# A change to a kernel

A Trainium2 kernel in Tile. Each change is traced through the code before it is run; then its result is given, and at the end why.

## The inputs

From the reference program:

~~~python
D_MODEL = 1024
BATCH = 1
SEQ = 256
DEPTH = 2
MIX_W = D_MODEL // 4
N_BRANCH = 4
CHUNK = 64
EPS = 1e-6
ROPE_BASE = 10000.0
CONV_K = 4
RET_HEADS = 4
RET_DK = MIX_W // RET_HEADS
RET_DV = MIX_W // RET_HEADS
SSD_HEADS = 4
SSD_P = MIX_W // SSD_HEADS
SSD_N = 128
SSD_GROUPS = 2
SSD_CONV_CH = MIX_W + 2 * SSD_GROUPS * SSD_N
GLA_HEADS = 4
GLA_DK = MIX_W // (2 * GLA_HEADS)
GLA_DV = MIX_W // GLA_HEADS
GLA_RANK = 16
GLA_TAU = 16.0
ML_HEADS = 4
ML_DK = MIX_W // ML_HEADS
ML_DV = MIX_W // ML_HEADS
D_FF = 2816
N_EXPERTS = 8
TOP_K = 2
EXPERT_FF = 2816
IN_SIZES = (
    MIX_W, MIX_W, MIX_W, MIX_W,
    MIX_W, SSD_CONV_CH, SSD_HEADS,
    GLA_HEADS * GLA_DK, GLA_HEADS * GLA_DK, MIX_W, MIX_W, GLA_RANK,
    2 * MIX_W, MIX_W, MIX_W, ML_HEADS, ML_HEADS,
    N_BRANCH * D_MODEL,
)
IN_COLS = sum(IN_SIZES)
MIX_WIDTH = D_MODEL
ATTN_WIDTH = MIX_WIDTH // 2
POOL_WIDTH = MIX_WIDTH - ATTN_WIDTH
HEAD_DIM = 64
N_HEADS = ATTN_WIDTH // HEAD_DIM
N_KV_HEADS = 2
def setup_inputs(seed=0):
    out = dict(first_inputs(seed))
    for name, value in second_inputs(seed + 1).items():
        if name != "x":
            out[name + "_2"] = value
    return out
def setup_inputs(seed=0):
    import zlib
    import numpy as np
    out = dict(_drawn_inputs(seed))
    spreads = {}
    factors = {'ret_norm_g': 7.205,
     'ssd_conv_b': 3.326,
     'ssd_norm_g': 4.197,
     'gla_b_alpha': 3.688,
     'gla_norm_g': 4.197,
     'ml_conv_b': 4.495,
     'ml_b_i': 64.0,
     'ml_norm_g': 8.0,
     'ffn_norm_g': 2.792,
     'b_in_2': 4.612,
     'g_pre_mix_2': 3.868,
     'g_post_mix_2': 4.072,
     'g_pre_ffn_2': 3.47,
     'g_post_ffn_2': 4.366}
    for name, (base, spread) in spreads.items():
        noise = np.random.default_rng([zlib.crc32(name.encode()), seed]).standard_normal(out[name].shape)
        drawn = base * np.exp(spread * noise) if base else spread * noise
        out[name] = jnp.asarray(drawn.astype(out[name].dtype))
    for name, factor in factors.items():
        out[name] = (out[name] * factor).astype(out[name].dtype)
    return out
~~~

## The kernel

This version passes the check below. Parts that the changes do not touch are left out, as marked.

~~~python
import math
import numpy as np
import concourse.bass as bass
import concourse.tile as tile
from concourse import mybir
F32 = mybir.dt.float32
F32R = mybir.dt.float32r
I32 = mybir.dt.int32
U32 = mybir.dt.uint32
AF = mybir.ActivationFunctionType
ALU = mybir.AluOpType
PSUM = bass.MemoryType.PSUM
AX = mybir.AxisListType
P = 128
T = 256
D = 1024
KD = D // P
FF = 2816
NF = FF // P
NE = 8
CAP = 128
EPS = 1e-6
NEG = -1.0e30
_SIZES = [("rq", 256), ("rk", 256), ("rv", 256), ("rg", 256), ("sz", 256), ("sx", 256), ("sb", 256), ("sc", 256),
          ("sdt", 4), ("gq", 128), ("gk", 128), ("gv", 256), ("gr", 256), ("ga", 16), ("mqkq", 256), ("mqkk", 256),
          ("mv", 256), ("mo", 256), ("mi", 4), ("mf", 4), ("gate", 4096)]
_OFF = {}
# ... lines 28 to 31 left out
WIN_ORDER = ["mqkq", "mqkk", "sx", "sb", "sc", "sz", "gr", "rg", "small|gq", "gk", "gv", "mv", "rq", "rk", "rv", "mo"]
SD_ROW, SI_ROW, SF_ROW, GA_ROW = 0, 32, 64, 96
class Layout:
    def __init__(self):
        self.at, self.n = {}, 0
    def add(self, name, n):
        self.at[name] = (self.n, n)
        self.n += n
def par_layout():
    p = Layout()
    for l in range(2):
        for n, w in (("mixg", 8), ("ffng", 8), ("sconvw", 24), ("sconvb", 6), ("mconvw", 16), ("mconvb", 4), ("retg", 2),
                     ("ssdg", 2), ("glag", 2), ("mlg", 2), ("glab", 1), ("ssdd", 2), ("sbias", 1), ("alog", 1), ("walpha", 128)):
            p.add(f"{n}{l}", w)
    p.add("fing", 8)
    p.add("adab", 96)
    p.add("router", 64)
    return p
def par2_layout():
    p = Layout()
    for l in range(2):
        for n, w in (("bin", 10), ("gprem", 8), ("gpostm", 8), ("gpref", 8), ("gpostf", 8),
                     ("pscale", 4), ("sinks", 8)):
            p.add(f"{n}2{l}", w)
    return p
def cst_layout():
    c = Layout()
    for n, w in (("bones", 128), ("perm", 128), ("cos", 256), ("sin", 256), ("cmask", 128),
                 ("lmask", 448), ("hm", 4), ("sgn", 1), ("fmask", 1)):
        c.add(n, w)
    return c
def cst2_layout():
    c = Layout()
    for n, w in (("perm2", 128), ("wmask", 384), ("rc", 64), ("inv", 1), ("invs", 1), ("triu", 128), ("iota", 256),
                 ("before", 64)):
        c.add(n, w)
    return c
PAR, PAR2, CST, CST2 = par_layout(), par2_layout(), cst_layout(), cst2_layout()
LEVELS = (64, 32, 16, 8, 4, 2, 1)
def constants():
    c = np.zeros((P, CST.n), np.float32)
    def put(name, a, arr=c, lay=CST):
        o, n = lay.at[name]
        arr[:, o:o + n] = np.asarray(a, np.float64).reshape(P, n).astype(np.float32)
# ... lines 76 to 131 left out
    def cols(v):
        v = np.ascontiguousarray(v).reshape(-1, P)
        return v.T
    par, par2 = (np.zeros((P, q.n), np.float32) for q in (PAR, PAR2))
    def put(name, a, rows=slice(0, P)):
        arr, lay = (par, PAR) if name in PAR.at else (par2, PAR2)
        o, n = lay.at[name]
        arr[rows, o:o + n] = np.asarray(a).reshape(-1, n)
# ... lines 140 to 172 left out
    def kcols(w, width=256):
        return w.reshape(KD, P, -1, width).transpose(2, 1, 0, 3).reshape(-1, P, KD * width)
    def krows(w, nk=2):
        return w.reshape(-1, nk, P, D).transpose(0, 2, 1, 3).reshape(-1, P, nk * D)
    for l in range(2):
        w = i["w_in"][l]
        def c(n):
            return w[:, _OFF[n][0]:_OFF[n][0] + _OFF[n][1]]
        small = np.zeros((D, P), np.float32)
# ... lines 182 to 189 left out
        w2 = i["w_in_2"][l]
# ... lines 191 to 199 left out
    def mcols(w):
        a = w[:, :, :2560].reshape(NE, 2, 4, P, 5, 512).transpose(0, 4, 1, 3, 2, 5).reshape(NE, 10, P, 2048)
        b = w[:, :, 2560:].reshape(NE, 8, P, 256).transpose(0, 2, 1, 3).reshape(NE, 1, P, 2048)
        return np.concatenate([a, b], 1).reshape(NE * 11, P, 2048)
# ... lines 204 to 206 left out
class Prog:
    def __init__(self, tc, a, out, stop=None):
        self.tc, self.nc, self.a, self.out, self.stop = tc, tc.nc, a, out, stop
        self.n = 0
        self.set, self.loaded, self.tabled, self.holds = None, None, [], []
    def tile(self, pool, shape, tag, dt=F32, bufs=None):
        self.n += 1
        return pool.tile(list(shape), dt, tag=tag, name=f"{tag}_{self.n}", bufs=bufs)
    def w(self, shape, tag, dt=F32, bufs=2):
        return self.tile(self.work, shape, tag, dt, bufs)
    def par(self, name, j=0, n=1, rows=slice(0, P)):
        lay, t = (PAR, self.par_t) if name in PAR.at else (PAR2, self.par2_t)
        o = lay.at[name][0] + j
        return t[rows, o:o + n]
    def cst(self, name):
        o, n = CST.at[name]
        return self.cst_t[:, o:o + n]
    def cst2(self, name):
        o, n = CST2.at[name]
        return self.cst2_t[:, o:o + n]
    def after(self, later, earlier):
        self.tc.add_manual_dep(later.ins, earlier.ins.name,
                               mybir.DependencyInfo(mybir.DependencyClass.NoSync, mybir.DependencyReason.DATA),
                               reason="activation tables in order")
    SETS = {"nle": "natural_log_exp_and_others", "silu": "silu_and_others", "sig": "sigmoid_and_others"}
    def group(self, name):
        if self.set == name:
            return
        self.set = name
        p = self.nc.scalar.preload_act_table_set(self.SETS[name])
        for i in self.tabled:
            self.after(p, i)
        if self.loaded is not None and not self.tabled:
            self.after(p, self.loaded)
        self.loaded, self.tabled = p, []
    def act(self, out, in_, func, **kw):
        i = self.nc.scalar.activation(out, in_, func, **kw)
        if func not in (AF.Copy, AF.Identity, AF.Square, AF.Abs):
            self.after(i, self.loaded)
            self.tabled.append(i)
        return i
# ... lines 248 to 262 left out
    def in_order(self):
        return self.tc.manual_schedule(engines={self.nc.vector.engine, self.nc.scalar.engine})
    def stt(self, out, a, s, b, op0, op1):
        return self.nc.vector.scalar_tensor_tensor(out, a, s, b, op0, op1)
    def mul(self, out, a, b):
        return self.nc.vector.tensor_tensor(out, a, b, ALU.mult)
    def add(self, out, a, b):
        return self.nc.vector.tensor_tensor(out, a, b, ALU.add)
    def sub(self, out, a, b):
        return self.nc.vector.tensor_tensor(out, a, b, ALU.subtract)
    def split(self, hi, lo, src):
        return self.nc.scalar.copy(hi, src), self.sub(lo, src, hi.bitcast(F32))
    def mm3(self, out, lh, ll, rh, rl, start, stop):
        m = self.nc.tensor.matmul
        i = m(out, lh, rh, start=start, stop=False, skip_group_check=True)
        m(out, lh, rl, start=False, stop=False, skip_group_check=True)
        m(out, ll, rh, start=False, stop=stop, skip_group_check=True)
        return i
    def ps(self, tag):
        return self.tile(self.psum, [P, 512], tag, bufs=self.banks[tag])
    def slot(self, tag, n, dt=F32, where=None):
        base, more = self.BASE[tag], self.more.get(tag, 0)
        if where is None:
            i = self.turn.get(tag, 0)
            self.turn[tag] = (i + 1) % (base + more)
            where = "base" if i < base else "more"
        if where == "base":
            return self.tile(self.ring, [P, n], tag, dt, base)
        return self.w([P, n], tag + "x", dt, more)
    def chunk(self, src, n=2048, where=None, cuts=1, spare=None):
        raw = self.slot("raw", 2048, where=where)
        for j in range(0, n, n // cuts):
# ... lines 295 to 309 left out
    def ahead(self, cuts=1):
        self.first = [self.chunk(q, where="base", cuts=cuts) for q in self.next]
    def kmajor(self, halves, width):
        out = []
        for hi, lo in halves:
            h, l = (t.rearrange("p (k c) -> p k c", c=width) for t in (hi, lo))
            out += [(h[:, k], l[:, k]) for k in range(hi.shape[-1] // width)]
        return out
    def wmode(self, ps, ws, xh, xl, ncol=2, start=True, stop=True):
        for k, (wh, wl) in enumerate(ws):
            for c in range(ncol):
                cs = slice(c * P, (c + 1) * P)
                self.mm3(ps[:, c * T:(c + 1) * T], wh[:, cs], wl[:, cs], xh[:, k], xl[:, k],
                         start and k == 0 and c == 0, stop and k == len(ws) - 1)
    def tmode(self, ps, ws, xh, xl):
        for k, (wh, wl) in enumerate(ws):
            for b in range(2):
                ts = slice(b * P, (b + 1) * P)
                self.mm3(ps[:, b * T:(b + 1) * T], xh[:, k, ts], xl[:, k, ts], wh, wl, k == 0 and b == 0, k == len(ws) - 1)
    def small(self, shape, tag, bufs=2):
        return self.tile(self.pers, shape, tag, F32, bufs)
    def square_sums(self, n, scale=None, tag="mm", add=None):
        s = self.small([P, 512], "sqs")
        ps = self.ps(tag)
# ... lines 334 to 349 left out
    def rsqrt(self, ms, scale, eps=None):
        r = self.w([P, 512], "t2", bufs=self.TB) if ms.shape[-1] == 512 else self.small([P, T], "rstd")
        self.act(r, ms, AF.Ln, scale=scale, bias=self.eps)
        self.act(r, r, AF.Exp, scale=-0.5)
        return r
    def pair(self, dp):
        return self.x[:, 2 * dp:2 * dp + 2].rearrange("p k t -> p (k t)")
    def half(self, banks, k):
        return banks[k // 2][:, k % 2 * T:k % 2 * T + T]
    def begin(self, g, shift=None, fin=None, alias=False):
        nc = self.nc
        W = T if shift is None else T + 2
# ... lines 362 to 403 left out
            def final():
                for k in range(KD):
                    self.stt(self.x[:, k], self.x[:, k], fin(k), r1, ALU.mult, ALU.mult)
            return r, out, final
        return r, out
    def places(self, tags, W):
        if W == T:
            ps = self.ps(tags[0])
            return [ps[:, c * T:c * T + T] for c in range(2)]
        return [self.ps(t)[:, :W] for t in tags]
    def raw_step(self, out, ws, k):
        g, shift, hi, lo = self.un
        wh, wl = ws[k]
        dp, j = divmod(k, 2)
        return [self.mm3(out[c], wh[:, c * P:c * P + P], wl[:, c * P:c * P + P], hi[dp][:, j], lo[dp][:, j],
                         k == 0 and (c == 0 or shift is not None), k == KD - 1) for c in range(2)]
    def raw(self, chunk, *tags):
        out = self.places(tags, T if self.un[1] is None else T + 2)
        ws = self.kmajor(chunk, 256)
        for k in range(KD):
            self.raw_step(out, ws, k)
        return out
    def settle(self, r, urgent=None):
        g, shift = self.un[:2]
        hh = self.tile(self.pers, [P, KD, T], "hh", F32R, 1)
        hl = self.tile(self.pers, [P, KD, T], "hl", F32R, 1)
        hs = []
        def scaled(dp):
            hs.append(self.small([P, 2, T], "xg", 3))
            for j in range(2):
                k = 2 * dp + j
                self.stt(hs[dp][:, j], self.x[:, k], g(k), r, ALU.mult, ALU.mult)
# ... lines 436 to 451 left out
    def rstd_of(self, pieces, scale):
        ps = self.ps("sm")
        for n, x in enumerate(pieces):
            sq = self.small([P, 2, T], "xg", 3).rearrange("p k t -> p (k t)")
            self.act(sq[:, :T], x, AF.Square)
            self.nc.tensor.matmul(ps[:, :T], self.ones, sq[:, :T], start=n == 0, stop=n == len(pieces) - 1)
        return self.rsqrt(ps[:, :T], scale)
    def conv(self, ps, wname, bname, j0, pad, r=None):
# ... lines 460 to 474 left out
    def scores(self, h, k, q, ps):
        r, t = slice(64 * (h % 2), 64 * (h % 2) + 64), h // 2
        m = self.nc.tensor.matmul
        m(ps[:, 0:256], k[r, t, 0:128], q[r, t, :], start=True, stop=True)
        m(ps[:, 256:384], k[r, t, 128:256], q[r, t, 128:256], start=True, stop=True)
    def values(self, po, h, v, s, tile=None, vs=None):
        t, r = (h // 2, slice(64 * (h % 2), 64 * (h % 2) + 64)) if tile is None else tile
        vs = slice(64 * h, 64 * h + 64) if vs is None else vs
        m = self.nc.tensor.matmul
        m(po[r, t * T:(t + 1) * T], v[:, 0, vs], s[:, 0:256], start=t == 0, stop=False, skip_group_check=True)
        m(po[r, t * T + 128:(t + 1) * T], v[:, 1, vs], s[:, 256:384], start=False, stop=True, skip_group_check=True)
    def row(self, src, r, ps):
        self.nc.tensor.matmul(ps, self.ident[:, r:r + 1].to_broadcast([P, P]), src, start=True, stop=True)
    def seg(self, rows, r, colT, h):
        ps = self.ps("sm")
        self.row(rows, r + h, ps[:, :T])
        e = self.w([P, 384], "seg", bufs=2)
        c = self.w([P, 2, P], "segd", bufs=2)
        for b in range(2):
            self.stt(c[:, b], ps[:, b * P:(b + 1) * P], colT[:, b, r + h:r + h + 1], self.cst("cmask"), ALU.add, ALU.min)
        self.act(e.rearrange("p (b i) -> p b i", b=3)[:, 0::2], c, AF.Exp)
        self.act(e[:, 128:256], ps[:, 128:256], AF.Exp, bias=colT[:, 2, r + h:r + h + 1])
        return e
    def headnorm(self, o, g, gate, extra=None):
        nc = self.nc
        sq = self.w([P, 512], "t2", bufs=self.TB)
        self.act(sq, o, AF.Square)
        ps = self.ps("sm")
# ... lines 503 to 518 left out
    def ysplit(self, y):
        yh = self.w([P, 2, T], "yh", F32R, bufs=2)
        yl = self.w([P, 2, T], "yl", F32R, bufs=2)
        self.split(yh.rearrange("p c t -> p (c t)"), yl.rearrange("p c t -> p (c t)"), y)
        return yh, yl
    def gla(self, sm, gq, gk, l):
        nc = self.nc
        ps = self.ps("sm")
# ... lines 527 to 553 left out
        ps = self.ps("sm")
# ... lines 555 to 569 left out
            ps = self.ps("sm")
# ... lines 571 to 585 left out
            ps = self.ps("sm")
# ... lines 587 to 591 left out
    def mixers(self, l):
# ... lines 593 to 597 left out
        def chunk(n):
            if n == "gk":
                return self.chunk(self.a[f"wgk{l}"][0], 1024)
            return self.chunk(self.a[f"win{l}"][names.index(n)])
        def wps(n):
            ps = self.ps("mm")
            self.wmode(ps, self.kmajor(chunk(n), 256), hh, hl)
            return ps
        def new(tag="u", bufs=None):
            return self.w([P, 2, T], tag, bufs=bufs or self.UB)
        def flat(t):
            return t.rearrange("p c t -> p (c t)")
# ... lines 610 to 621 left out
        ps = wps("small|gq")
        sm, gq, gk = self.w([P, T], "sml", bufs=1), self.w([P, T], "gqs", bufs=1), self.w([P, T], "gks", bufs=1)
# ... lines 624 to 657 left out
        pt = self.ps("sm")
# ... lines 659 to 684 left out
        po = self.ps("sm")
# ... lines 686 to 695 left out
            ps = self.ps("sm")
            self.scores(h, mk, mq, ps)
            self.stt(s[:, h], ps[:, :384], 0.125, e, ALU.mult, ALU.mult)
        po, pd, pe = self.ps("sm"), self.ps("sm"), self.ps("sm")
# ... lines 700 to 712 left out
        pt = self.ps("sm")
# ... lines 714 to 719 left out
            ps = self.ps("sm")
# ... lines 721 to 726 left out
        po = self.ps("sm")
# ... lines 728 to 742 left out
            p2 = self.ps("sm")
# ... lines 744 to 758 left out
            ps = self.ps("sm")
# ... lines 760 to 762 left out
        po = self.ps("sm")
# ... lines 764 to 799 left out
        mh = self.tile(self.pers, [P, KD, T], "hh", F32R, 1)
        ml = self.tile(self.pers, [P, KD, T], "hl", F32R, 1)
# ... lines 802 to 813 left out
        self.tail = lambda k: self.add(self.x[:, k], self.x[:, k], self.half(pss, k))
    def ffn(self, w1, w3, w2, begun, shifted=False, filler=0):
        r, out = begun
        acc = []
        nfp = NF // 2
        def second(f, gh, gl, where=None):
            ws = self.kmajor(self.chunk(w2[f], where=where), 1024)
            if f == nfp - 1:
                self.ahead()
            for dp in range(4):
                if f == 0:
                    acc.append(self.ps("mm"))
                self.wmode(acc[dp], [(a[:, dp * 256:dp * 256 + 256], b[:, dp * 256:dp * 256 + 256]) for a, b in ws], gh, gl,
                           start=f == 0, stop=f == nfp - 1)
        before = None
        for f in range(nfp):
# ... lines 830 to 833 left out
            pp = []
            for q, w in enumerate((w1, w3)):
                if f < 2:
                    t = self.w([P, 2, T], "t2", bufs=self.TB)
# ... lines 838 to 844 left out
                    ps = self.ps("sm")
# ... lines 846 to 858 left out
            urgent = self.split(gh.rearrange("p c t -> p (c t)"), gl.rearrange("p c t -> p (c t)"), u)
            if before is not None:
                second(*before)
            before = (f, gh, gl)
            if f == 1:
                self.wait(self.act(self.cact, self.cact, AF.Silu), late=True)
            if f:
                self.modulate(filler * f // (nfp - 1) - filler * (f - 1) // (nfp - 1))
        second(*before, where="more")
        return acc
    def ffn0(self, filler):
        self.group("nle")
        begun = self.begin(lambda k: self.par("ffng0", k))
        self.group("silu")
        acc = self.ffn(self.a["ffn1"], self.a["ffn3"], self.a["ffn2"], begun, filler=filler)
        self.tail = lambda k: self.add(self.x[:, k], self.x[:, k], self.half(acc, k))
    def route(self, ps, rcol):
        nc = self.nc
        def new(n=NE, bufs=1):
            self.n += 1
            return self.w([P, 2, n], f"r{self.n}", bufs=bufs)
        m = nc.tensor.matmul
        lg, sel, gate, rank, n, tmp = (new() for _ in range(6))
        nc.vector.tensor_copy(lg.rearrange("p b e -> p (b e)"), ps[:, :2 * NE])
        gt, eq = (self.w([P, 2, NE, NE], q, bufs=1) for q in ("gt", "eq"))
        mine, other = lg[:, :, :, None].to_broadcast([P, 2, NE, NE]), lg[:, :, None, :].to_broadcast([P, 2, NE, NE])
        nc.vector.tensor_tensor(eq, other, mine, ALU.is_equal)
        self.mul(eq, eq, self.cst2("before").rearrange("p (i j) -> p i j", i=NE)[:, None].to_broadcast([P, 2, NE, NE]))
        nc.vector.tensor_tensor(gt, other, mine, ALU.is_gt)
        self.add(gt, gt, eq)
        nc.vector.tensor_reduce(n, gt, AX.X, ALU.add)
        nc.vector.tensor_scalar(sel, n, 1.5, None, ALU.is_lt)
        ps = self.ps("sm")
        m(ps[:, 0:8], self.cst2("triu"), sel[:, 0], start=True, stop=True, skip_group_check=True)
        m(ps[:, 8:16], self.cst2("triu"), sel[:, 1], start=False, stop=False, skip_group_check=True)
        m(ps[:, 8:16], self.ones, sel[:, 0], start=False, stop=True, skip_group_check=True)
        nc.vector.tensor_copy(rank.rearrange("p b e -> p (b e)"), ps[:, :16])
        def rest():
            oh = [new(), new()]
            first = [new(1), new(1)]
            nc.vector.tensor_scalar(oh[0], n, 0.5, None, ALU.is_lt)
            self.sub(oh[1], sel, oh[0])
            for j in range(2):
                self.mul(tmp, oh[j], lg)
                nc.vector.tensor_reduce(first[j], tmp, AX.X, ALU.add)
            e, r = new(1), new(1)
            self.sub(e, first[1], first[0])
            self.mul(e, e, rcol[:, :, None])
            self.act(e, e, AF.Exp)
            nc.vector.tensor_scalar(r, e, 1.0, None, ALU.add)
            nc.vector.reciprocal(r, r)
            self.mul(e, e, r)
            self.mul(gate, oh[0], r.to_broadcast([P, 2, NE]))
            self.mul(tmp, oh[1], e.to_broadcast([P, 2, NE]))
            self.add(gate, gate, tmp)
            m(ps[:, 16:24], self.ones, sel[:, 0], start=False, stop=False, skip_group_check=True)
            m(ps[:, 16:24], self.ones, sel[:, 1], start=False, stop=True, skip_group_check=True)
            cnt = self.w([P, 1], "cnt", bufs=1)
            nc.vector.tensor_reduce(cnt, ps[:, 16:24], AX.X, ALU.max)
            return cnt
        return sel, gate, rank, rest
    def gather(self, sel, gate, rank, iota, meanwhile=None):
        nc = self.nc
        m = nc.tensor.matmul
        G = self.w([P, 2, CAP], "G", F32R, 2)
        Gg = self.w([P, 2, CAP], "Gg", F32, 2)
        for b in range(2):
            i = nc.vector.tensor_scalar(G[:, b], iota, rank[:, b], sel[:, b], ALU.is_equal, ALU.mult)
        if meanwhile is not None:
            self.holds = [(6, (self.sorted, i))]
            meanwhile()
        xh = self.w([P, KD, CAP], "xgh", F32R, 2)
        xl = self.w([P, KD, CAP], "xgl", F32R, 2)
        for q in range(2):
            for src, dst, eng in ((self.hth, xh, nc.scalar.copy), (self.htl, xl, nc.vector.tensor_copy)):
                ps = self.ps("sm")
                for k in range(4):
                    for b in range(2):
                        c = (4 * q + k) * P
                        m(ps[:, k * P:(k + 1) * P], src[:, b, c:c + P], G[:, b], start=k == 0 and b == 0, stop=b == 1,
                          skip_group_check=True)
                eng(dst[:, 4 * q:4 * q + 4], ps.rearrange("p (k s) -> p k s", k=4))
        for b in range(2):
            nc.vector.tensor_scalar(Gg[:, b], iota, rank[:, b], gate[:, b], ALU.is_equal, ALU.mult)
        pt = self.ps("sm")
        for b in range(2):
            nc.tensor.transpose(pt[:, b * P:(b + 1) * P], Gg[:, b], self.ident)
        for b in range(2):
            m(pt[:, T:T + 1], G[:, b].bitcast(F32), self.rcol[:, b:b + 1], start=b == 0, stop=b == 1, skip_group_check=True)
        st = self.w([P, T + 1], "St", bufs=2)
        nc.scalar.copy(st, pt[:, :T + 1])
        return xh, xl, st
    def width(self, f):
        return 512 if f < 5 else 256
    def up(self, cx, f, w1, w3, where=None, here=None):
        xh, xl, st = cx
        width = self.width(f)
        pp = []
        for n, w in enumerate((w1, w3)):
            ps = self.ps("mm")
            for j in range(2 if f < 5 else 1):
                ws = self.kmajor(here[j] if here is not None and n == 0 else self.chunk(w(2 * f + j), where=where), width)
                for k, (a, b) in enumerate(ws):
                    kk = 4 * j + k
                    self.mm3(ps[:, :width], xh[:, kk], xl[:, kk], a, b, kk == 0, kk == KD - 1)
            pp.append(ps)
        rs = st[:, T:T + 1]
        u = self.w([P, 512], "mu", bufs=2)
        self.act(u[:, :width], pp[0][:, :width], AF.Silu, scale=rs)
        self.stt(u[:, :width], pp[1][:, :width], rs, u[:, :width], ALU.mult, ALU.mult)
        return u
    def down(self, py, f, u, w2, where=None):
        nc = self.nc
        width = self.width(f)
        nk = width // P
        pt = self.ps("sm")
        for k in range(nk):
            nc.tensor.transpose(pt[:, k * P:(k + 1) * P], u[:, k * P:(k + 1) * P], self.ident)
        gh = self.w([P, 512], "mgh", F32R, 2)
        gl = self.w([P, 512], "mgl", F32R, 2)
        self.split(gh[:, :width], gl[:, :width], pt[:, :width])
        for j in range(nk // 2):
            ws = self.kmajor(self.chunk(w2(2 * f + j), where=where), 1024)
            for k, (a, b) in enumerate(ws):
                c = slice((2 * j + k) * P, (2 * j + k + 1) * P)
                for n in range(2):
                    ns = slice(512 * n, 512 * n + 512)
                    self.mm3(py[n], gh[:, c], gl[:, c], a[:, ns], b[:, ns], f == 0 and j == 0 and k == 0,
                             f == 5 and j == nk // 2 - 1 and k == 1)
    def scatter(self, cx, py):
        y = self.w([P, D], "my", bufs=2)
        for n in range(2):
            self.nc.scalar.copy(y[:, 512 * n:512 * n + 512], py[n])
        for dp in range(4):
            ps = self.ps("mm")
            for c in range(2):
                self.nc.tensor.matmul(ps[:, c * T:(c + 1) * T], y[:, (2 * dp + c) * P:(2 * dp + c + 1) * P], cx[2][:, :T],
                                      start=True, stop=True)
            self.add(self.pair(dp), self.pair(dp), ps)
    def moe(self):
        nc = self.nc
        m = nc.tensor.matmul
        self.group("nle")
        self.hth, self.htl = (self.tile(self.pers, [P, KD, T], n, F32R, 1).rearrange("p (b k) t -> p b (k t)", b=2) for n in ("hh", "hl"))
        pl = self.ps("sm")
        s = self.small([P, 512], "sqs")
        wr = self.w([P, KD, NE], "wr", bufs=1)
        self.mul(wr, self.par("router", 0, KD * NE).rearrange("p (k e) -> p k e", k=KD),
                 self.par("ffng1", 0, KD)[:, :, None].to_broadcast([P, KD, NE]))
        for dp in range(4):
            for j in range(2):
                self.tail(2 * dp + j)
            hf = self.w([P, 2, T], "hfm", bufs=2)
            pt = self.ps("sm")
            for j in range(2):
                k = 2 * dp + j
                self.act(hf[:, j], self.x[:, k], AF.Copy, scale=self.par("ffng1", k))
                for b in range(2):
                    c = slice(b * P, b * P + P)
                    m(pl[:, b * NE:(b + 1) * NE], self.x[:, k, c], wr[:, k], start=k == 0 and b == 0, stop=k == KD - 1,
                      skip_group_check=True)
                    nc.tensor.transpose(pt[:, (2 * b + j) * P:(2 * b + j + 1) * P], hf[:, j, c], self.ident)
            sq = s if dp == 0 else self.small([P, 2, T], "xg", 3).rearrange("p k t -> p (k t)")
            self.act(sq, self.pair(dp), AF.Square)
            if dp > 0:
                nc.gpsimd.tensor_tensor(s, s, sq, ALU.add)
            self.sorted, _ = self.split(*(t[:, :, dp * 2 * P:(dp + 1) * 2 * P] for t in (self.hth, self.htl)),
                                        pt.rearrange("p (b c) -> p b c", b=2))
        ps = self.ps("sm")
        for b in range(2):
            for j in range(2):
                m(ps[:, b:b + 1], s[:, j * T + b * P:j * T + b * P + P], self.ones[:, 0:1], start=b == 0 and j == 0, stop=j == 1,
                  skip_group_check=True)
        self.rcol = self.w([P, 2], "rcol", bufs=1)
        self.act(self.rcol, ps[:, :2], AF.Ln, scale=1.0 / D, bias=self.eps)
        self.act(self.rcol, self.rcol, AF.Exp, scale=-0.5)
        sel, gate, rank, rest = self.route(pl, self.rcol)
        iota = self.cst2("iota")
        most = self.w([P, 1], "most", I32, 1)
        def meanwhile():
            nc.vector.tensor_copy(most, rest())
            self.group("silu")
        lists = self.tc.dram_tile([NE, P, 6], F32, name="lists")
        def args(e, j):
            return (t[:, :, e:e + 1] for t in (sel, gate, rank))
        def w(name, e):
            return lambda j: self.a[name][11 * e + j]
        before, cx = None, self.gather(*args(0, 0), iota[:, :CAP], meanwhile)
        for e in range(NE):
            py = None
            for f in range(6):
                u = self.up(cx, f, w("moe1", e), w("moe3", e), here=self.first if e == 0 and f == 0 else None)
                if f == 4:
                    follow = None if e == NE - 1 else self.gather(*args(e + 1, 0), iota[:, :CAP])
                if before is not None:
                    self.down(*before[:4])
                    if before[1] == 5:
                        self.scatter(before[4], before[0])
                if f == 0:
                    py = [self.ps("sm") for _ in range(2)]
                before = (py, f, u, w("moe2", e), cx)
            if e == 0:
                packed = self.w([P, NE, 6], "packed", bufs=1)
                for n, t in enumerate((sel, gate, rank)):
                    nc.vector.tensor_copy(packed[:, :, 2 * n:2 * n + 2], t.rearrange("p b e -> p e b"))
                nc.sync.dma_start(lists.rearrange("e p c -> p e c"), packed)
                self.group("silu")
                self.cossin = self.rotary_tables()
            cx = follow
        self.ahead()
        self.down(*before[:4], where="more")
        self.scatter(before[4], before[0])
        with self.tc.If(nc.values_load(most[0:1, 0:1], min_val=0, max_val=T) > CAP):
            with self.tc.For_i(0, NE, 1) as e:
                mine = self.w([P, 3, 2, 1], "mine", bufs=1)
                nc.sync.dma_start(mine.rearrange("p n b o -> p (n b o)"), lists[bass.ds(e, 1)].rearrange("e p c -> p (e c)"))
                w1, w3, w2 = (lambda j, w=w: self.a[w][bass.ds(e * 11 + j, 1)].rearrange("e p c -> p (e c)")
                              for w in ("moe1", "moe3", "moe2"))
                cx = self.gather(mine[:, 0], mine[:, 1], mine[:, 2], iota[:, CAP:2 * CAP])
                py = [self.ps("sm") for _ in range(2)]
                for f in range(6):
                    u = self.up(cx, f, w1, w3, where="more")
                    self.down(py, f, u, w2, where="more")
                self.scatter(cx, py)
        self.tail = lambda k: None
    def rotary_tables(self):
        nc = self.nc
        pi = self.w([P, T], "pos", I32, 1)
        nc.sync.dma_start(pi, self.a["pos"])
        ang = self.w([P, T], "ang", bufs=1)
        nc.vector.tensor_copy(ang, pi)
        nc.vector.tensor_scalar(ang, ang, self.cst2("inv"), None, ALU.mult)
        k, t = self.w([P, T], "angk", bufs=1), self.w([P, T], "angt", bufs=1)
        magic = 1.5 * 2.0 ** 23
        for step in (2048.0, 1.0):
            nc.vector.tensor_scalar(k, ang, 1.0 / (2.0 * math.pi * step), magic, ALU.mult, ALU.add)
            nc.vector.tensor_scalar(k, k, -magic, None, ALU.add)
            rest = 2.0 * math.pi * step
            for n in range(4):
                if n < 3:
                    part = math.ldexp(math.floor(math.ldexp(math.frexp(rest)[0], 11)), math.frexp(rest)[1] - 11)
                else:
                    part = rest
                rest -= part
                self.stt(ang, k, -part, ang, ALU.mult, ALU.add)
        cos, sin = self.tile(self.pers, [P, T], "cos2", bufs=1), self.tile(self.pers, [P, T], "sin2", bufs=1)
        lim = 3.1415925
        nc.vector.tensor_scalar(t, ang, lim, -lim, ALU.min, ALU.max)
        self.act(sin, t, AF.Sin)
        nc.vector.tensor_scalar(sin, sin, self.cst2("invs"), None, ALU.mult)
        self.act(t, ang, AF.Abs)
        nc.vector.tensor_scalar(t, t, -1.0, math.pi / 2, ALU.mult, ALU.add)
        self.act(cos, t, AF.Sin)
        return cos, sin
    def modulate(self, n, raw=None, junk=None):
        nc = self.nc
        for _ in range(n):
            l, m = divmod(self.step, 48)
            self.step += 1
            t = self.w([P, D], "ada", bufs=3) if raw is None else raw()
            nc.sync.dma_start(t, self.a[f"ada{l}"][m])
            j = self.w([P, D], "junk", mybir.dt.bfloat16, 1) if junk is None else junk()
            self.wait(nc.vector.tensor_tensor_reduce(j, t, self.cact, 1.0, self.par("adab", self.step - 1), ALU.mult, ALU.add,
                                                     self.mod[l][:, m:m + 1]), late=True)
    def post(self, acc, g, gate):
        gg = self.small([P, 8], "gg")
        self.mul(gg, g, gate)
        put = self.square_sums(4, tag="sm", add=self.nc.vector.tensor_tensor)
        for dp in range(4):
            ms = put(dp, acc[dp])
        r = self.rsqrt(ms, 1.0 / D)
        def tail(k):
            t = self.w([P, 512], "t2", bufs=self.TB)[:, :T]
            self.stt(t, self.half(acc, k), gg[:, k:k + 1], r, ALU.mult, ALU.mult)
            self.add(self.x[:, k], self.x[:, k], t)
        self.tail = tail
    def gain(self, g, scale):
        gs = self.w([P, 8], "gs", bufs=2)
        self.stt(gs, scale, 1.0, g, ALU.add, ALU.mult)
        return gs
    def attention(self, l, mod, cos, sin):
# ... lines 1140 to 1145 left out
        if l == 0:
            fin = lambda k: self.par("fing", k)
            self.mul(gs, gs, self.par("fing", 0, 8))
        shift = mod[:, 0:8]
        r, out, *final = self.begin(lambda k: gs[:, k:k + 1], shift, fin)
        win = self.a[f"win2{l}"]
        bin_ = self.par("bin" + g, 0, 10)
        qk = self.w([P, 6, T], "qk", bufs=1)
        bias = self.w([P, 10], "bias", bufs=1)
        def evac(ps, j, dst):
            self.mul(dst, ps[:, :T], r)
            self.add(bias[:, j:j + 1], ps[:, T:T + 1], bin_[:, j:j + 1])
            nc.scalar.activation(dst, dst, AF.Identity, bias=bias[:, j:j + 1])
        def rotate(c):
            n = c.stop - c.start
            ps = self.ps("sm")
            m(ps[:, :n * T], self.cst2("perm2"), qk[:, c].rearrange("p n t -> p (n t)"), start=True, stop=True)
            t = self.w([P, 512], "t2", bufs=4)
            tv, pv = (q[:, :n * T].rearrange("p (n t) -> p n t", n=n) for q in (t, ps))
            self.mul(qk[:, c], qk[:, c], cos[:, None].to_broadcast([P, n, T]))
            self.mul(tv, pv, sin[:, None].to_broadcast([P, n, T]))
            self.add(qk[:, c], qk[:, c], tv)
# ... lines 1168 to 1175 left out
        ps = self.ps("sm")
# ... lines 1177 to 1180 left out
        mx, sm = self.w([P, 8, 2], "mx", bufs=1), self.w([P, 8, 2], "smx", bufs=1)
# ... lines 1182 to 1189 left out
                ps = self.ps("sm")
# ... lines 1191 to 1203 left out
        mh, ml = (self.tile(self.pers, [P, KD, T], n, F32R, 1) for n in ("hh", "hl"))
        def values(j):
            po = self.ps("sm")
            for h in heads[4 * j:4 * j + 4]:
                pt = self.ps("sm")
                for q in range(3):
                    nc.tensor.transpose(pt[:, q * P:(q + 1) * P], pr[:, h, q * P:(q + 1) * P], self.ident)
                s = self.w([P, 384], "s2", bufs=3)
                nc.scalar.copy(s, pt[:, :384])
                kv = h // 4
                self.values(po, h, v, s, (h % 2, slice(64 * kv, 64 * kv + 64)), slice(64 * kv, 64 * kv + 64))
            c = slice(4 + 2 * j, 6 + 2 * j)
            self.split(*(t[:, c].rearrange("p k t -> p (k t)") for t in (mh, ml)), po)
        softmax(0)
        up = self.w([P, 4, T], "up", bufs=1)
        pw = self.w([P, 4, P], "pw", bufs=1)
        nc.sync.dma_start(pw.rearrange("p q d -> p (q d)"), self.a[f"poolw{l}"])
        def pool(j):
            ua, ub = self.w([P, 2, T + 16], "ua", bufs=2), self.w([P, 2, T + 16], "ub", bufs=2)
            for t in (ua, ub):
                nc.gpsimd.memset(t[:, :, :16], 0.0)
            for c, p in enumerate(self.raw(self.chunk(win[3 + j]), "mm", "mm")):
                evac(p, 6 + 2 * j + c, ua[:, c, 16:])
            nc.vector.tensor_copy(up[:, 2 * j:2 * j + 2], ua[:, :, 16:])
            src, dst = ua, ub
            for q in range(2 * j + 2):
# ... lines 1230 to 1233 left out
                if q >= 2 * j:
                    self.stt(up[:, q, 16:], dst[:, k, 32:], 1.0 / w, up[:, q, 16:], ALU.mult, ALU.subtract)
                    hd = self.w([P, 16], "hd", bufs=2)
                    self.mul(hd, dst[:, k, 16:32], self.cst2("rc")[:, 16 * q:16 * q + 16])
                    self.sub(up[:, q, :16], hd, up[:, q, :16])
                src, dst = dst, src
        def project(j):
            for q in (2 * j, 2 * j + 1):
                ps = self.ps("sm")
                m(ps[:, :T], pw[:, q], up[:, q], start=True, stop=True)
                sc = self.par("pscale" + g, q)
                self.act(mh[:, q], ps[:, :T], AF.Copy, scale=sc)
                self.stt(ml[:, q], ps[:, :T], sc, mh[:, q].bitcast(F32), ALU.mult, ALU.subtract)
        acc = []
        def out_chunk(j, where=None):
            ws = self.kmajor(self.chunk(self.a[f"wout2{l}"][j], where=where), D)
            if j == 3:
                self.ahead()
            k = slice(2 * j, 2 * j + 2)
            for dp in range(4):
                if j == 0:
                    acc.append(self.ps("mm"))
                c = slice(dp * 256, dp * 256 + 256)
                self.wmode(acc[dp], [(a[:, c], b[:, c]) for a, b in ws], mh[:, k], ml[:, k], start=j == 0, stop=j == 3)
# ... lines 1258 to 1269 left out
        out_chunk(1)
        out_chunk(2, "more")
        out_chunk(3, "more")
        self.post(acc, self.par("gpostm" + g, 0, 8), mod[:, 16:24])
    def ffn2(self, l, mod, filler):
        g = f"2{l}"
        self.group("nle")
        gs = self.gain(self.par("gpref" + g, 0, 8), mod[:, 32:40])
        begun = self.begin(lambda k: gs[:, k:k + 1], mod[:, 24:32])
        self.group("silu")
        acc = self.ffn(self.a[f"wg2{l}"], self.a[f"wu2{l}"], self.a[f"wd2{l}"], begun, True, filler)
        self.group("nle")
        self.post(acc, self.par("gpostf" + g, 0, 8), mod[:, 40:48])
    HOLD = 4
    UB, TB, GB, SB, GT, YB = 11, 4, 6, 2, 6, 2
    ADA = (12, 28, 12, 36, 8)
    BASE = {"raw": 3, "wh": 4, "wl": 4}
    def run(self):
        from contextlib import ExitStack
        tc, nc = self.tc, self.nc
        with ExitStack() as ctx:
            def pool(name, **kw):
                return ctx.enter_context(tc.tile_pool(name=name, bufs=1, **kw))
            self.pers, self.ring, self.psum = pool("pers"), pool("ring"), pool("psum", space=PSUM)
            self.banks, self.more, self.turn = {"mm": 4, "sm": 4}, {}, {}
            a = self.a
            self.x = self.tile(self.pers, [P, KD, T], "x")
            self.par_t = self.tile(self.pers, [P, PAR.n], "par")
            nc.sync.dma_start(self.pair(0), a["x"][:, :512])
            nc.sync.dma_start(self.par_t, a["par"])
            self.next = (a["win0"][0], a["win0"][1])
            self.ahead(cuts=2)
            for dp in range(1, 4):
                nc.sync.dma_start(self.pair(dp), a["x"][:, dp * 512:dp * 512 + 512])
            self.ident = self.tile(self.pers, [P, P], "ident")
            nc.sync.dma_start(self.ident, a["ident"])
            self.ones = self.tile(self.pers, [P, P], "ones")
            nc.vector.memset(self.ones, 1.0)
            self.eps = self.tile(self.pers, [P, 1], "eps")
            nc.vector.memset(self.eps, EPS)
            self.mod = [self.tile(self.pers, [P, 48], f"mod{l}") for l in range(2)]
            self.tail = lambda k: None
            self.step = 0
            phases = (
                (self.mix0, {}, ("ffn1", 0), ("ffn3", 0)),
                (self.ff0, {"raw": 3, "wh": 3, "wl": 3}, ("win1", 0), ("win1", 1)),
                (self.mix1, {}, ("moe1", 0), ("moe1", 1)),
                (self.moe1, {"raw": 3, "wh": 3, "wl": 3}, ("win20", 2), ("win20", 0)),
                (self.att0, {"raw": 2, "wh": 3, "wl": 3}, ("wg20", 0), ("wu20", 0)),
                (self.ffb0, {"raw": 3, "wh": 4, "wl": 4}, ("win21", 2), ("win21", 0)),
                (self.att1, {"raw": 2, "wh": 3, "wl": 3}, ("wg21", 0), ("wu21", 0)),
                (self.ffb1, {"raw": 3, "wh": 4, "wl": 4}),
            )
            for n, (phase, self.more, *follow) in enumerate(phases):
                self.next = [a[name][j] for name, j in follow]
                self.turn = {"raw": 2}
                if self.more:
                    self.turn.update({"wh": 4, "wl": 4})
                with tc.tile_pool(name=f"work{n}", bufs=1, reuse_waits="tile") as self.work:
                    done = phase()
                    if done is not None:
                        for dp in range(4):
                            for j in range(2):
                                self.tail(2 * dp + j)
                            nc.sync.dma_start(self.out[0][:, 2 * dp:2 * dp + 2].rearrange("p k t -> p (k t)"), self.pair(dp))
                        return
    def load(self, name, n, tag):
        t = self.w([P, n], tag, bufs=1)
        self.nc.sync.dma_start(t, self.a[name])
        return t
    def mix(self, l):
        nc = self.nc
        self.cst_t = self.load("cst", CST.n, "cst")
        self.pad = [self.w([P, 2, T + 3], f"pad{j}", bufs=1) for j in range(2)]
        for t in self.pad:
            nc.gpsimd.memset(t[:, :, 0:3], 0.0)
        self.gk_t = [self.w([P, T], f"gkt{j}", bufs=1) for j in range(2)]
        for t in self.gk_t:
            nc.gpsimd.memset(t, 0.0)
        self.ipad = self.w([P, T], "ipad", bufs=1)
        nc.gpsimd.memset(self.ipad, 0.0)
        self.ones_v = self.ones.rearrange("p (b c) -> p b c", b=2)
        self.mixers(l)
        if self.stop == f"x{l}":
            return True
    def mix0(self):
        return self.mix(0)
    def mix1(self):
        return self.mix(1)
    def ff0(self):
        self.par2_t = self.load("par2", PAR2.n, "par2")
        self.cact = self.load("cbc", D, "cact")
        self.ffn0(filler=self.ADA[1])
        if self.stop == "f0":
            return True
    def moe1(self):
        self.cst2_t = self.load("cst2", CST2.n, "cst2")
        self.moe()
        if self.stop == "f1":
            return True
    def att(self, l):
        self.cst2_t = self.load("cst2", CST2.n, "cst2")
        self.par2_t = self.load("par2", PAR2.n, "par2")
        self.attention(l, self.mod[l], *self.cossin)
    def ffb(self, l):
        self.par2_t = self.load("par2", PAR2.n, "par2")
        self.cact = self.load("cbc", D, "cact")
        self.ffn2(l, self.mod[l], self.ADA[3 + l])
        if l == 1 or self.stop == "b2l0":
            return True
    def att0(self):
        return self.att(0)
    def att1(self):
        return self.att(1)
    def ffb0(self):
        return self.ffb(0)
    def ffb1(self):
        return self.ffb(1)
_INS = [
    "x", "mix_norm_g", "w_in", "ret_norm_g", "ssd_conv_w", "ssd_conv_b", "ssd_dt_bias", "ssd_a_log", "ssd_d", "ssd_norm_g",
    "gla_w_alpha", "gla_b_alpha", "gla_norm_g", "ml_conv_w", "ml_conv_b", "ml_b_i", "ml_b_f", "ml_norm_g", "w_branch", "w_out",
    "ffn_norm_g", "ffn_w1", "ffn_w3", "ffn_w2", "router_w", "moe_w1", "moe_w3", "moe_w2", "final_norm_g", "c_2", "positions_2",
    "ada_w_2", "ada_b_2", "w_in_2", "b_in_2", "sinks_2", "pool_w_2", "pool_scale_2", "w_out_2", "w_gate_2", "w_up_2", "w_down_2",
    "g_pre_mix_2", "g_post_mix_2", "g_pre_ffn_2", "g_post_ffn_2",
]
def kernel(**inputs):
    import concourse.bacc as _bacc
    from concourse.bass_utils import run_bass_kernel_spmd as _run
    nc = _bacc.Bacc("TRN2", target_bir_lowering=False, num_devices=1)
    arrays, aps = {}, {}
    for name, a in host_arrays({n: inputs[n] for n in _INS}).items():
        arrays[f"in_{name}_dram"] = a
        aps[name] = nc.dram_tensor(f"in_{name}_dram", a.shape, mybir.dt.from_np(a.dtype), kind="ExternalInput").ap()
    out = nc.dram_tensor("out_0_dram", [P, KD, T], F32, kind="ExternalOutput").ap()
    with tile.TileContext(nc, schedule_with_timeline_sim=True) as tc:
        Prog(tc, aps, [out]).run()
    r = _run(nc, [arrays], core_ids=[0])
    y = np.asarray(r.results[0]["out_0_dram"]).reshape(P, KD, T)
    return np.ascontiguousarray(y.transpose(2, 1, 0).reshape(1, T, D))
~~~

## The check

Each version is built for the chip and then run in the instruction-level simulator with its race detector on. The run must end, and the outputs must be finite and agree with the reference within bounds. A version can fail by a data race, a semaphore race, a deadlock, NaN or inf, wrong values, a read of memory that it has not written, or a refusal by the build. The simulator fills memory that was never written with NaN and refuses most reads of bytes that still belong to an earlier tile. Tile gives a tile its slot at its first write; tiles of one tag take their slots in the order in which the code first writes them, while other ready work may be reordered; a deadlock over slots is found when the kernel is built. The race detector takes semaphore waits and drains, with what follows from them, as order. Queue order serves between TensorE's matmuls and transposes, except in the row-tile case below; on another engine it does not order a compute instruction's write after an earlier compute instruction's read, whatever the distance. It also counts as data races, when nothing orders them, two engines on one PSUM bank and 32-partition quadrant, reads included; two matmuls from different row tiles of one tiling mode into one bank and quadrant; and two Pool instructions in which different Q7 cores both read or both write the same 16 partitions, the cores being counted from each operand's start partition. A wait on an engine's compute instruction covers its earlier compute instructions. Most reads of SBUF or PSUM bytes last written under another tensor's name are refused, padding included.

## Change 1, to the kernel above

~~~diff
--- before.py
+++ after.py
@@ -1002,13 +1002,13 @@
         self.hth, self.htl = (self.tile(self.pers, [P, KD, T], n, F32R, 1).rearrange("p (b k) t -> p b (k t)", b=2) for n in ("hh", "hl"))
         pl = self.ps("sm")
         s = self.small([P, 512], "sqs")
-        wr = self.w([P, KD, NE], "wr", bufs=1)
+        wr = self.small([P, KD, NE], "wr", 1)
         self.mul(wr, self.par("router", 0, KD * NE).rearrange("p (k e) -> p k e", k=KD),
                  self.par("ffng1", 0, KD)[:, :, None].to_broadcast([P, KD, NE]))
         for dp in range(4):
             for j in range(2):
                 self.tail(2 * dp + j)
-            hf = self.w([P, 2, T], "hfm", bufs=2)
+            hf = self.small([P, 2, T], "xg", 3)
             pt = self.ps("sm")
             for j in range(2):
                 k = 2 * dp + j
@@ -1024,15 +1024,15 @@
                 nc.gpsimd.tensor_tensor(s, s, sq, ALU.add)
             self.sorted, _ = self.split(*(t[:, :, dp * 2 * P:(dp + 1) * 2 * P] for t in (self.hth, self.htl)),
                                         pt.rearrange("p (b c) -> p b c", b=2))
+        self.rcol = self.w([P, 2], "rcol", bufs=1)
+        sel, gate, rank, rest = self.route(pl, self.rcol)
         ps = self.ps("sm")
         for b in range(2):
             for j in range(2):
                 m(ps[:, b:b + 1], s[:, j * T + b * P:j * T + b * P + P], self.ones[:, 0:1], start=b == 0 and j == 0, stop=j == 1,
                   skip_group_check=True)
-        self.rcol = self.w([P, 2], "rcol", bufs=1)
         self.act(self.rcol, ps[:, :2], AF.Ln, scale=1.0 / D, bias=self.eps)
         self.act(self.rcol, self.rcol, AF.Exp, scale=-0.5)
-        sel, gate, rank, rest = self.route(pl, self.rcol)
         iota = self.cst2("iota")
         most = self.w([P, 1], "most", I32, 1)
         def meanwhile():
@@ -1043,6 +1043,19 @@
             return (t[:, :, e:e + 1] for t in (sel, gate, rank))
         def w(name, e):
             return lambda j: self.a[name][11 * e + j]
+        def beyond():
+            with self.tc.If(nc.values_load(most[0:1, 0:1], min_val=0, max_val=T) > CAP):
+                with self.tc.For_i(0, NE, 1) as e:
+                    mine = self.w([P, 3, 2, 1], "mine", bufs=1)
+                    nc.sync.dma_start(mine.rearrange("p n b o -> p (n b o)"), lists[bass.ds(e, 1)].rearrange("e p c -> p (e c)"))
+                    w1, w3, w2 = (lambda j, w=w: self.a[w][bass.ds(e * 11 + j, 1)].rearrange("e p c -> p (e c)")
+                                  for w in ("moe1", "moe3", "moe2"))
+                    cx = self.gather(mine[:, 0], mine[:, 1], mine[:, 2], iota[:, CAP:2 * CAP])
+                    py = [self.ps("sm") for _ in range(2)]
+                    for f in range(6):
+                        u = self.up(cx, f, w1, w3, where="more")
+                        self.down(py, f, u, w2, where="more")
+                    self.scatter(cx, py)
         before, cx = None, self.gather(*args(0, 0), iota[:, :CAP], meanwhile)
         for e in range(NE):
             py = None
@@ -1054,6 +1067,8 @@
                     self.down(*before[:4])
                     if before[1] == 5:
                         self.scatter(before[4], before[0])
+                        if e == 1:
+                            beyond()
                 if f == 0:
                     py = [self.ps("sm") for _ in range(2)]
                 before = (py, f, u, w("moe2", e), cx)
@@ -1068,18 +1083,6 @@
         self.ahead()
         self.down(*before[:4], where="more")
         self.scatter(before[4], before[0])
-        with self.tc.If(nc.values_load(most[0:1, 0:1], min_val=0, max_val=T) > CAP):
-            with self.tc.For_i(0, NE, 1) as e:
-                mine = self.w([P, 3, 2, 1], "mine", bufs=1)
-                nc.sync.dma_start(mine.rearrange("p n b o -> p (n b o)"), lists[bass.ds(e, 1)].rearrange("e p c -> p (e c)"))
-                w1, w3, w2 = (lambda j, w=w: self.a[w][bass.ds(e * 11 + j, 1)].rearrange("e p c -> p (e c)")
-                              for w in ("moe1", "moe3", "moe2"))
-                cx = self.gather(mine[:, 0], mine[:, 1], mine[:, 2], iota[:, CAP:2 * CAP])
-                py = [self.ps("sm") for _ in range(2)]
-                for f in range(6):
-                    u = self.up(cx, f, w1, w3, where="more")
-                    self.down(py, f, u, w2, where="more")
-                self.scatter(cx, py)
         self.tail = lambda k: None
     def rotary_tables(self):
         nc = self.nc
@@ -1305,6 +1308,8 @@
             nc.sync.dma_start(self.ident, a["ident"])
             self.ones = self.tile(self.pers, [P, P], "ones")
             nc.vector.memset(self.ones, 1.0)
+            self.par2_t = self.tile(self.pers, [P, PAR2.n], "par2")
+            nc.sync.dma_start(self.par2_t, a["par2"])
             self.eps = self.tile(self.pers, [P, 1], "eps")
             nc.vector.memset(self.eps, EPS)
             self.mod = [self.tile(self.pers, [P, 48], f"mod{l}") for l in range(2)]
@@ -1357,7 +1362,6 @@
     def mix1(self):
         return self.mix(1)
     def ff0(self):
-        self.par2_t = self.load("par2", PAR2.n, "par2")
         self.cact = self.load("cbc", D, "cact")
         self.ffn0(filler=self.ADA[1])
         if self.stop == "f0":
@@ -1369,10 +1373,8 @@
             return True
     def att(self, l):
         self.cst2_t = self.load("cst2", CST2.n, "cst2")
-        self.par2_t = self.load("par2", PAR2.n, "par2")
         self.attention(l, self.mod[l], *self.cossin)
     def ffb(self, l):
-        self.par2_t = self.load("par2", PAR2.n, "par2")
         self.cact = self.load("cbc", D, "cact")
         self.ffn2(l, self.mod[l], self.ADA[3 + l])
         if l == 1 or self.stop == "b2l0":
~~~

### Trace

1. Hunks in order.
 - `wr` moves from the work pool to `pers` (tag `wr`, 1 slot, 8·8·4 = 256 B). `hf` moves from tag `hfm` (2 slots in work) to tag `xg` (3 slots in `pers`).
 - `self.rcol = self.w(...)` and `self.route(pl, self.rcol)` now precede the `ps` matmuls and the Ln/Exp that fill `rcol`.
 - The If/For_i overflow block becomes `beyond()`, defined after `w`.
 - `beyond()` is called when `before[1] == 5` and `e == 1`, after `scatter`.
 - The old If block after the last `scatter` is removed.
 - `par2_t` becomes a `pers` tile loaded once in `run`; the loads in `ff0`, `att` and `ffb` are removed.

2. `wr`. `self.small([P, KD, NE], "wr", 1)` gives `[128, 8, 8]` F32. The writer is `self.mul(wr, ...)`, which covers the whole tile, and the readers are `wr[:, k]` in the `pl` matmuls. Shape and dtype are unchanged, and no other printed line uses that tag.

3. `hf` on tag `xg`. Is there a cycle over three slots when `sq` also draws on them? First-write order is: dp 0: hf0 (`sq` is `s`); dp 1: hf1, sq1; dp 2: hf2, sq2; dp 3: hf3, sq3.
 - hf2 is the fourth tile and takes a slot freed by hf0, whose only readers are the four transposes of dp 0.
 - sq2 needs hf1 or sq1 back; sq1 is read by the `nc.gpsimd.tensor_tensor(s, s, sq, ALU.add)` of dp 1.
 - hf3 and sq3 repeat the pattern. Every release depends on earlier code only, so no tile waits for a later one.
 Both tiles are `[P, 2, T]` F32, 2048 B. `hf[:, 0]` and `hf[:, 1]` are both written before their own transposes, and `sq` is written whole through `self.pair(dp)`. ScalarE rewriting a slot that TensorE or Pool read is a cross-engine reuse, for which Tile emits the waits.

4. `pt` shares the "sm" tag with `pl`: `pl` holds one bank of four and `pt` rotates over three, as before. The ScalarE copy and VectorE subtract of `split` both read `pt`, serialized per bank by Tile, and this hunk does not touch them.

5. `route` before `rcol` is filled. Does `route` read `rcol` early? The body uses `ps[:, :2 * NE]` (that is `pl`), `lg`, `eq`, `gt`, `n`, `sel`, then its own `ps`, and `rank`. The only read is `self.mul(e, e, rcol[:, :, None])`, inside `rest()`. `rest()` is called by `meanwhile()`, inside `gather`, which is reached after both `self.act(self.rcol, ...)` lines. In traced order the write precedes the read, so a true dependency is recorded. The `rcol` slot is taken at the Ln, its first write.

6. PSUM banks there. First-write order is now: `pl`, the `pt` tiles, route's `ps`, then rcol's `ps`. Route's bank stays live until `nc.vector.tensor_reduce(cnt, ps[:, 16:24], ...)`. `pl` is released after the `lg` copy and rcol's bank after the Ln. At most `pl`, one tail `pt`, route and rcol are live: four banks. Route's first write needs `sel`, which comes from `pl`, and never rcol's bank; rcol's bank then waits on nothing later than itself.

7. Written-bits in those banks. In route, `start=True` on columns 0:8 clears the bank, 8:16 then overwrites and accumulates, and 16:24 in `rest` finds clear bits. The Trainium skill's PSUM page says a start clears the whole 2 KiB bank on the written quadrants. The rcol matmuls with `start=b == 0 and j == 0` go to a different tile, hence a different bank, so they do not clear route's bits. Columns b=1 there find clear bits and overwrite.

8. Activation sets. Ln, Exp and the Exp of `rest` stay under `group("nle")`; `group("silu")` follows in `meanwhile` and depends on everything in `tabled`. Route issues no table function outside `rest`. The order is kept.

9. Names in `beyond`. `cx`, `py`, `e`, `f`, `u`, `w1`, `w3`, `w2` and `mine` are assigned inside the function and so are local; the outer `cx` (expert 1) survives. `lists`, `most` and `iota` exist before the definition. The generator's `w=w` is its own loop variable. No shadowing fault.

10. The call point. At e=0, f=0, `before` is None. At e=1, f=0, `before = (py, 5, u, ..., cx of expert 0)`, so `down`, `scatter`, then `beyond()`. For e=2..7, `e == 1` is false. It is traced exactly once. `packed` and its DMA into `lists` were traced at the end of e=0, and `mine` reads `lists` after that, so Tile tracks the DRAM dependency. `most` was written in `meanwhile`, before the first `up`.

11. Slots live across the If. Held are expert 1's `xgh`, `xgl`, `St` (one of two each) and its f=0 `u` (one of two "mu"). Inside the body:
 - `gather` takes one free slot each of `xgh`, `xgl`, `St`: expert 0's, free once its `up` calls and the preceding `scatter` are done.
 - `up(0)` takes the remaining "mu"; `down(0)` reads it in transposes and frees it; `up(1)` then takes it, and so on to f=5. One slot is enough because `down(py, f, u, ...)` follows each `up` directly.
 - `my`, `mgh`, `mgl` are held by nobody outside.

12. After the If, expert 2's `gather` at e=1, f=4 needs a second `xgh`. Would it be expert 1's, still read by `up(cx, 5)`? Slots come from the free pool, and the body's tile is released at its `up` and `scatter`, so that slot is free and expert 1's need not be.

13. PSUM across the If. Expert 1's `py` is created after the call (`if f == 0: py = ...`), and expert 0's `py` was read out by `scatter`. All four "sm" are free inside: `gather` rotates, `py` holds two, `down`'s `pt` one. Expert 1's f=0 "mm" banks were consumed by the Silu and `stt` of `up`. None stays occupied.

14. Weight slots inside: `where="more"` uses tags `rawx`, etc., and `slot` changes `turn` only when `where is None`, so the outer rotation is undisturbed. Earlier outside chunks precede in code and have all their readers before the If. Part of `chunk` and `wait` is left out; no claim is made on them. `holds` is consumed by code not printed.

15. Values if the branch is taken. `scatter` adds into `x` between expert 0 and expert 1 rather than last. `x` has no other reader in that stretch, since `gather` reads `hth`/`htl`, which stay live to expert 7. The sum changes only in rounding. The Silu inside depends on `self.loaded`, the silu load before the If, and no other set is loaded before the phase ends.

16. `par2`. `[128, 108]`, 432 B, is written by one DMA in `run` under one tile before any phase. Its readers (`gpref2`, `bin2`, `sinks2`, `pscale2` among them) come in att/ffb. `ff0`'s printed lines read no PAR2 name before or after. Each removed load was the only write of its own old tile, and every reader now goes through `self.par2_t` of `pers`.

17. Space. `pers` grows by 704 B, padding included; ff0/att/ffb give back 448 and moe gives back 256 + 4096. The mix phases grow by 704 B and att by 256 B. Their totals need tags in left-out lines and cannot be formed; the growth is small.

18. Weighing. The riskiest new access is the If body running while expert 1's context and `u` are live; it closes on the two-slot tags with one slot free and on `py` being created after the call. The late fill of `rcol` closes on the read inside `rest()` being the only one in `route`, and on `gather` being reached after the fill. The remaining risk is the uncounted 704 B in the mix phases and unseen holds in `chunk`. The forecast is a pass.

Verdict before the run: it passes the check (chance of passing: 80 in 100).

### Result

The version deadlocked.

~~~text
DeadlockException: Deadlock detected!
Tile raw_1836_10868 (needed by I-10869, InstDMACopy from kernel.py::295) is waiting for a slot of tag 'raw' of pool 'ring' (bufs=3); all of that tag's slots are held by raw_1800_10722, raw_1805_10744, raw_1830_10845.
Tile mu_1613_9958 (needed by I-9796, BassTileConditionalBlock from kernel.py::1047) is waiting for a slot of tag 'mu' of pool 'work3' (bufs=2); only 1 of that tag's slots is held (by mu_1564_9731), but this control-flow block can't start until as many are free as its body uses.
If the tiles on a line above must be live at the same time, raise bufs= for their tag or give some of them another tag.
  line 1406, in kernel: with tile.TileContext(nc, schedule_with_timeline_sim=True) as tc:
~~~

## Trying a fix

The second message line names the If block: `mu_1613_9958` is a tile of its body, and `mu_1564_9731` holds one of the two slots. The call at `e == 1`, f=0 is traced after `u = self.up(...)`, while the `down` that reads this `u` comes one iteration later. So the slot is freed only behind the block. The body writes six `mu` tiles and the block asks for both slots before it starts; step 11 counted one as enough. Moving the call from the phase's end to `if e == 1:` set this off. The three held `raw` slots on the first line are likely later chunks stalled behind the block. A repair must give the body `u` slots that the outer pipeline never holds. A third `mu` slot might merely let the body claim three; a separate tag keeps the call's place.

~~~diff
--- before.py
+++ after.py
@@ -964,5 +964,5 @@
             pp.append(ps)
         rs = st[:, T:T + 1]
-        u = self.w([P, 512], "mu", bufs=2)
+        u = self.w([P, 512], "mu" if where is None else "mux", bufs=2 if where is None else 1)
         self.act(u[:, :width], pp[0][:, :width], AF.Silu, scale=rs)
         self.stt(u[:, :width], pp[1][:, :width], rs, u[:, :width], ALU.mult, ALU.mult)
~~~

Only `beyond` passes `where` to `up`, so its six tiles share one slot of `mux`, each read by its own `down` before the next, and nothing outside holds it. The slot adds 2048 B to work3, below the 4352 B that `hfm` and `wr` gave up, even with 704 B more in `pers`. `xgh`, `xgl` and `St` need one free slot each and have it. Left over are unseen holds in `chunk` and space in other phases; a pass is likelier. Chance of passing: 77 in 100.

The patched version passed the check.

The run confirms the cause: with the body's tiles on `mux`, the build finds no deadlock and the check passes, though the patched version was not run on a chip. It cures the fault and keeps the call's place. It gives up 2048 B, and inside the body each `u` waits for the previous `down`. Separate slots are not the only repair, as the try's "must" has it: at the phase's end, where the block stood before the change, no `u` is live across it and the tag can be shared. Whether a third `mu` slot would also do was not run. The reading of the `raw` line rests partly on left-out lines.

## Why change 1 failed

An `If` is scheduled as one discrete unit, and the message adds that it starts only when the slots its body uses are free. A tile that is live across it, with a reader that cannot run before it, therefore keeps its slot out of reach. Before the change the block followed the last `down` and `scatter`, where no `u` was waiting for a reader.

On a chip. The build stops while the instructions are being ordered, so no program exists and nothing reaches a chip.

The trace in hindsight. Step 11 named the right tile, "its f=0 `u` (one of two "mu")", then closed with "One slot is enough because `down(py, f, u, ...)` follows each `up` directly". That assumed the body may start with one slot and recycle it, as straight-line code can.

Six `up` calls on a two-slot tag should have raised the question whether both slots are required, and the next question: which instruction frees expert 1's `u`, and can it run before the block? The printed order answers the second. Its `down` is traced after `beyond()`, and its transposes of `u` write a `pt` of tag `sm`, whose first write must follow those of the body's `sm` tiles. The patched version leaves that order alone and takes the body off the tag.

Step 18 repeated the error by closing the riskiest access on "two-slot tags with one slot free". Of its remaining doubts, the space was not where the build stopped. The message's first line does name a copy on tag `raw`, which `chunk` uses, but a patch to `up` alone cleared that line too.

To carry over. When an `If` or loop block is moved into a software pipeline, list each tile live across it whose reader cannot run before it, and check that its tag still has free as many slots as the tiles first written in the block's body use: here both `mu` slots for six `mu` tiles, not the one slot that a single `up` and `down` pair needs.
